# Reordering the normalisation and FFN-operand schedule (`PLAN_NORM`) around the two-slot `rope` pool

A Trainium2 kernel in Tile, reviewed for correctness before it was run.

## The reference

~~~python
import math
import numpy as np
import jax
import jax.numpy as jnp
from jax import lax
D_MODEL = 1024
BATCH = 1
SEQ = 512
DEPTH = 1
HEAD_DIM = 64
ROPE_THETA = 10000.0
NORM_EPS = 1e-6
NEG_INF = -1e30
DIFF_HEADS = 4
DIFF_V_DIM = 2 * HEAD_DIM
DIFF_WIDTH = DIFF_HEADS * DIFF_V_DIM
Q_BLOCK = 128
NSA_HEADS = 8
NSA_KV_GROUPS = 2
NSA_HEADS_PER_GROUP = NSA_HEADS // NSA_KV_GROUPS
NSA_WIDTH = NSA_HEADS * HEAD_DIM
KV_COLS = NSA_KV_GROUPS * HEAD_DIM
CMP_BLOCK = 32
CMP_STRIDE = 16
CMP_HIDDEN = 4 * HEAD_DIM
SLC_BLOCK = 64
SLC_TOPK = 16
WINDOW = 512
NSA_Q_BLOCK = 64
N_BRANCHES = 3
MIX_WIDTH = DIFF_WIDTH + NSA_WIDTH
IN_COLS = 2 * DIFF_HEADS * 2 * HEAD_DIM + DIFF_WIDTH + NSA_WIDTH + 6 * KV_COLS + NSA_HEADS * N_BRANCHES
D_FF = ((8 * D_MODEL + 3 * 256 - 1) // (3 * 256)) * 256
kernel_name = 'hybrid_diffattn_nsa_block'
def rms_norm(x, g):
    xf = x.astype(jnp.float32)
    y = xf * lax.rsqrt(jnp.mean(xf * xf, axis=-1, keepdims=True) + NORM_EPS)
    return (y * g.astype(jnp.float32)).astype(x.dtype)
def rope_tables(S):
    inv = 1.0 / (ROPE_THETA ** (jnp.arange(0, HEAD_DIM, 2, dtype=jnp.float32) / HEAD_DIM))
    ang = jnp.arange(S, dtype=jnp.float32)[:, None] * inv[None, :]
    return jnp.cos(ang), jnp.sin(ang)
def apply_rope(x, cos, sin):
    x1, x2 = jnp.split(x, 2, axis=-1)
    c = cos.astype(x.dtype)
    s = sin.astype(x.dtype)
    return jnp.concatenate([x1 * c - x2 * s, x1 * s + x2 * c], axis=-1)
def masked_softmax(s, mask):
    p = jax.nn.softmax(jnp.where(mask, s, NEG_INF), axis=-1)
    return jnp.where(mask, p, 0.0)
def diff_attention(q, k, v, lam):
    B, H, _, S, d = q.shape
    scale = d ** -0.5
    kpos = jnp.arange(S)
    def block(i):
        s0 = i * Q_BLOCK
        qb = lax.dynamic_slice_in_dim(q, s0, Q_BLOCK, axis=3)
        s = jnp.einsum('bhmqd,bhmkd->bhmqk', qb, k).astype(jnp.float32) * scale
        qpos = s0 + jnp.arange(Q_BLOCK)
        mask = kpos[None, :] <= qpos[:, None]
        p = jax.nn.softmax(jnp.where(mask, s, NEG_INF), axis=-1)
        a = p[:, :, 0] - lam * p[:, :, 1]
        return jnp.einsum('bhqk,bhke->bhqe', a.astype(v.dtype), v)
    o = lax.map(block, jnp.arange(S // Q_BLOCK))
    return o.transpose(1, 0, 3, 2, 4).reshape(B, S, H, v.shape[-1])
def compress_tokens(t, tok_idx, pos, w1, w2):
    blocks = t[:, :, tok_idx] + pos.astype(t.dtype)
    flat = blocks.reshape(blocks.shape[0], blocks.shape[1], blocks.shape[2], -1)
    return jax.nn.silu(flat @ w1) @ w2
def selection_overlap(n_cmp, n_sel):
    c0 = np.arange(n_cmp)[:, None] * CMP_STRIDE
    s0 = np.arange(n_sel)[None, :] * SLC_BLOCK
    ov = np.clip(np.minimum(c0 + CMP_BLOCK, s0 + SLC_BLOCK) - np.maximum(c0, s0), 0, None)
    return (ov / CMP_BLOCK).astype(np.float32)
def nsa_attention(q, kc_tok, vc_tok, ks, vs, kw, vw, gates,
                  k_pos, k_w1, k_w2, v_pos, v_w1, v_w2):
    B, G, Hg, S, d = q.shape
    dt = q.dtype
    scale = d ** -0.5
    QB = NSA_Q_BLOCK
    n_cmp = (S - CMP_BLOCK) // CMP_STRIDE + 1
    n_sel = S // SLC_BLOCK
    top_n = min(SLC_TOPK, n_sel)
    tok_idx = np.arange(n_cmp)[:, None] * CMP_STRIDE + np.arange(CMP_BLOCK)[None, :]
    kc = compress_tokens(kc_tok, tok_idx, k_pos, k_w1, k_w2)
    vc = compress_tokens(vc_tok, tok_idx, v_pos, v_w1, v_w2)
    cmp_end = jnp.asarray(tok_idx[:, -1])
    overlap = jnp.asarray(selection_overlap(n_cmp, n_sel))
    ks_blk = ks.reshape(B, G, n_sel, SLC_BLOCK, d)
    vs_blk = vs.reshape(B, G, n_sel, SLC_BLOCK, d)
    kw_pad = jnp.pad(kw, ((0, 0), (0, 0), (WINDOW, 0), (0, 0)))
    vw_pad = jnp.pad(vw, ((0, 0), (0, 0), (WINDOW, 0), (0, 0)))
    gather_blocks = jax.vmap(jax.vmap(lambda t, i: t[i]))
    blk = jnp.arange(n_sel)
    def block(i):
        s0 = i * QB
        qb = lax.dynamic_slice_in_dim(q, s0, QB, axis=3)
        gb = lax.dynamic_slice_in_dim(gates, s0, QB, axis=3)
        qpos = s0 + jnp.arange(QB)
        sc = jnp.einsum('bghqd,bgnd->bghqn', qb, kc).astype(jnp.float32) * scale
        pc = masked_softmax(sc, cmp_end[None, :] <= qpos[:, None])
        o_cmp = jnp.einsum('bghqn,bgnd->bghqd', pc.astype(dt), vc)
        imp = jnp.einsum('bghqn,nj->bgqj', pc, overlap)
        cur = qpos // SLC_BLOCK
        valid = blk[None, :] * SLC_BLOCK <= qpos[:, None]
        forced = (blk[None, :] == 0) | (blk[None, :] == cur[:, None]) | (blk[None, :] == cur[:, None] - 1)
        imp = jnp.where(forced, jnp.inf, jnp.where(valid, imp, -jnp.inf))
        _, sel = lax.top_k(imp, top_n)
        kg = gather_blocks(ks_blk, sel)
        vg = gather_blocks(vs_blk, sel)
        tpos = sel[..., None] * SLC_BLOCK + jnp.arange(SLC_BLOCK)
        smask = (tpos <= qpos[:, None, None]).reshape(B, G, 1, QB, top_n * SLC_BLOCK)
        ss = jnp.einsum('bghqd,bgqnld->bghqnl', qb, kg).astype(jnp.float32) * scale
        ps = masked_softmax(ss.reshape(B, G, Hg, QB, top_n * SLC_BLOCK), smask)
        o_slc = jnp.einsum('bghqm,bgqmd->bghqd', ps.astype(dt),
                           vg.reshape(B, G, QB, top_n * SLC_BLOCK, d))
        kwb = lax.dynamic_slice_in_dim(kw_pad, s0, WINDOW + QB, axis=2)
        vwb = lax.dynamic_slice_in_dim(vw_pad, s0, WINDOW + QB, axis=2)
        wpos = s0 - WINDOW + jnp.arange(WINDOW + QB)
        wmask = (wpos[None, :] <= qpos[:, None]) & (wpos[None, :] > qpos[:, None] - WINDOW) & (wpos[None, :] >= 0)
        sw = jnp.einsum('bghqd,bgkd->bghqk', qb, kwb).astype(jnp.float32) * scale
        pw = masked_softmax(sw, wmask)
        o_win = jnp.einsum('bghqk,bgkd->bghqd', pw.astype(dt), vwb)
        return gb[..., 0:1] * o_cmp + gb[..., 1:2] * o_slc + gb[..., 2:3] * o_win
    o = lax.map(block, jnp.arange(S // QB))
    return o.transpose(1, 0, 4, 2, 3, 5).reshape(B, S, G * Hg * d)
def hybrid_mixer(h, layer, w_in, lambda_q1, lambda_k1, lambda_q2, lambda_k2, diff_subln,
                 k_cmp_pos, k_cmp_w1, k_cmp_w2, v_cmp_pos, v_cmp_w1, v_cmp_w2, w_out):
    B, S, _ = h.shape
    cos, sin = rope_tables(S)
    proj = h @ w_in
    sizes = [DIFF_HEADS * 2 * HEAD_DIM, DIFF_HEADS * 2 * HEAD_DIM, DIFF_WIDTH, NSA_WIDTH,
             KV_COLS, KV_COLS, KV_COLS, KV_COLS, KV_COLS, KV_COLS, NSA_HEADS * N_BRANCHES]
    dq, dk, dv, nq, kc, vc, ks, vs, kw, vw, gt = jnp.split(
        proj, np.cumsum(sizes)[:-1].tolist(), axis=-1)
    dq = apply_rope(dq.reshape(B, S, DIFF_HEADS, 2, HEAD_DIM).transpose(0, 2, 3, 1, 4), cos, sin)
    dk = apply_rope(dk.reshape(B, S, DIFF_HEADS, 2, HEAD_DIM).transpose(0, 2, 3, 1, 4), cos, sin)
    dv = dv.reshape(B, S, DIFF_HEADS, DIFF_V_DIM).transpose(0, 2, 1, 3)
    lam_init = 0.8 - 0.6 * math.exp(-0.3 * layer)
    f32 = jnp.float32
    lam = (jnp.exp(jnp.sum(lambda_q1.astype(f32) * lambda_k1.astype(f32)))
           - jnp.exp(jnp.sum(lambda_q2.astype(f32) * lambda_k2.astype(f32))) + lam_init)
    o_diff = diff_attention(dq, dk, dv, lam)
    o_diff = (rms_norm(o_diff, diff_subln) * (1.0 - lam_init)).reshape(B, S, DIFF_WIDTH)
    def q_heads(t):
        return t.reshape(B, S, NSA_KV_GROUPS, NSA_HEADS_PER_GROUP, HEAD_DIM).transpose(0, 2, 3, 1, 4)
    def kv_heads(t):
        return t.reshape(B, S, NSA_KV_GROUPS, HEAD_DIM).transpose(0, 2, 1, 3)
    nq = apply_rope(q_heads(nq), cos, sin)
    kc = apply_rope(kv_heads(kc), cos, sin)
    ks = apply_rope(kv_heads(ks), cos, sin)
    kw = apply_rope(kv_heads(kw), cos, sin)
    gates = jax.nn.sigmoid(gt.reshape(B, S, NSA_KV_GROUPS, NSA_HEADS_PER_GROUP, N_BRANCHES)
                           .transpose(0, 2, 3, 1, 4))
    o_nsa = nsa_attention(nq, kc, kv_heads(vc), ks, kv_heads(vs), kw, kv_heads(vw), gates,
                          k_cmp_pos, k_cmp_w1, k_cmp_w2, v_cmp_pos, v_cmp_w1, v_cmp_w2)
    return jnp.concatenate([o_diff, o_nsa], axis=-1) @ w_out
def setup_inputs(seed: int = 0) -> dict:
    key = jax.random.key(seed)
    k = jax.random.split(key, 24)
    L = DEPTH
    def nrm(kk, shape, scale):
        return jax.random.normal(kk, shape, jnp.float32) * scale
    def gain(kk, n):
        return 1.0 + 0.05 * jax.random.normal(kk, (L, n), jnp.float32)
    cmp_in = CMP_BLOCK * HEAD_DIM
    return {
        'x': nrm(k[0], (BATCH, SEQ, D_MODEL), 1.0),
        'attn_pre_norm': gain(k[1], D_MODEL),
        'w_in': nrm(k[2], (L, D_MODEL, IN_COLS), D_MODEL ** -0.5),
        'lambda_q1': nrm(k[3], (L, HEAD_DIM), 0.1),
        'lambda_k1': nrm(k[4], (L, HEAD_DIM), 0.1),
        'lambda_q2': nrm(k[5], (L, HEAD_DIM), 0.1),
        'lambda_k2': nrm(k[6], (L, HEAD_DIM), 0.1),
        'diff_subln': gain(k[7], DIFF_V_DIM),
        'k_cmp_pos': nrm(k[8], (L, CMP_BLOCK, HEAD_DIM), 0.1),
        'k_cmp_w1': nrm(k[9], (L, cmp_in, CMP_HIDDEN), cmp_in ** -0.5),
        'k_cmp_w2': nrm(k[10], (L, CMP_HIDDEN, HEAD_DIM), CMP_HIDDEN ** -0.5),
        'v_cmp_pos': nrm(k[11], (L, CMP_BLOCK, HEAD_DIM), 0.1),
        'v_cmp_w1': nrm(k[12], (L, cmp_in, CMP_HIDDEN), cmp_in ** -0.5),
        'v_cmp_w2': nrm(k[13], (L, CMP_HIDDEN, HEAD_DIM), CMP_HIDDEN ** -0.5),
        'w_out': nrm(k[14], (L, MIX_WIDTH, D_MODEL), MIX_WIDTH ** -0.5),
        'attn_post_norm': gain(k[15], D_MODEL),
        'ffn_pre_norm': gain(k[16], D_MODEL),
        'w_gate': nrm(k[17], (L, D_MODEL, D_FF), D_MODEL ** -0.5),
        'w_up': nrm(k[18], (L, D_MODEL, D_FF), D_MODEL ** -0.5),
        'w_down': nrm(k[19], (L, D_FF, D_MODEL), D_FF ** -0.5),
        'ffn_post_norm': gain(k[20], D_MODEL),
    }
def reference(x, attn_pre_norm, w_in, lambda_q1, lambda_k1, lambda_q2, lambda_k2, diff_subln,
              k_cmp_pos, k_cmp_w1, k_cmp_w2, v_cmp_pos, v_cmp_w1, v_cmp_w2, w_out,
              attn_post_norm, ffn_pre_norm, w_gate, w_up, w_down, ffn_post_norm):
    for l in range(DEPTH):
        h = rms_norm(x, attn_pre_norm[l])
        mix = hybrid_mixer(h, l, w_in[l], lambda_q1[l], lambda_k1[l], lambda_q2[l], lambda_k2[l],
                           diff_subln[l], k_cmp_pos[l], k_cmp_w1[l], k_cmp_w2[l],
                           v_cmp_pos[l], v_cmp_w1[l], v_cmp_w2[l], w_out[l])
        x = x + rms_norm(mix, attn_post_norm[l])
        h = rms_norm(x, ffn_pre_norm[l])
        f = (jax.nn.silu(h @ w_gate[l]) * (h @ w_up[l])) @ w_down[l]
        x = x + rms_norm(f, ffn_post_norm[l])
    return x
_drawn_inputs = setup_inputs
def setup_inputs(seed=0):
    import zlib
    import numpy as np
    out = dict(_drawn_inputs(seed))
    spreads = {}
    factors = {'lambda_q2': 200.0, 'k_cmp_pos': 22.89, 'lambda_q1': 3.63}
    for name, (base, spread) in spreads.items():
        noise = np.random.default_rng([zlib.crc32(name.encode()), seed]).standard_normal(out[name].shape)
        drawn = base * np.exp(spread * noise) if base else spread * noise
        out[name] = jnp.asarray(drawn.astype(out[name].dtype))
    for name, factor in factors.items():
        out[name] = (out[name] * factor).astype(out[name].dtype)
    return out
~~~

## The kernel before

This version deadlocked:

~~~text
DeadlockException: Deadlock detected!
Tile rope_3886 (needed by I-3887, InstActivation from kernel.py::930) is waiting for a slot of tag 'rope' (without tag= or offset=, a tile's tag is its name) of pool 'r' (bufs=2); all of that tag's slots are held by rope_2783, rope_3881.
If the tiles on a line above must be live at the same time, raise bufs= for their tag or give some of them another tag.
  line 1388, in kernel: with tile.TileContext(nc, schedule_with_timeline_sim=True) as tc:
~~~

Parts that the change does not touch are left out, as marked.

~~~python
from contextlib import ExitStack
import numpy as np
import concourse.bass as bass
import concourse.tile as tile
from concourse import mybir
from concourse._compat import with_exitstack
F32 = mybir.dt.float32
F32R = mybir.dt.float32r
BF16 = mybir.dt.bfloat16
AF = mybir.ActivationFunctionType
OP = mybir.AluOpType
AX = mybir.AxisListType
PSUM = bass.MemoryType.PSUM
P = 128
D_MODEL = 1024
SEQ = 512
NT = SEQ // P
NK = D_MODEL // P
HEAD_DIM = 64
HALF = HEAD_DIM // 2
ROPE_THETA = 10000.0
EPS = 1e-6
NEG_INF = -1e30
DIFF_HEADS = 4
NSA_HEADS = 8
GROUPS = 2
HPG = NSA_HEADS // GROUPS
CMP_BLOCK = 32
CMP_STRIDE = 16
NCMP = (SEQ - CMP_BLOCK) // CMP_STRIDE + 1
NPAD = 32
CMP_HIDDEN = 4 * HEAD_DIM
NLH = CMP_BLOCK // 2
D_FF = ((8 * D_MODEL + 3 * 256 - 1) // (3 * 256)) * 256
NF = D_FF // P
LAM_INIT = 0.8 - 0.6 * float(np.exp(0.0))
NVG = 4 * HEAD_DIM + 3 * NSA_HEADS
DQ0, DK0, KCVC, DQ1, DK1, NQ0, KSKW, NQ1 = range(8)
SCALE = HEAD_DIM ** -0.5
WARM = 12
PLAN = """
gc wu xL0 xH0 fL4 fh4 fl4 xL1 xH1 xW1 xL2 xH2 xW2 xL3 xH3 xW3 fL5 fh5 fl5 xL4 xH4 xL5 xH5 xL6 xH6 xL7 xH7 xl0 xl1
xl2 xl3 xl4 xl5 xl6 xl7 F4.0 F4.1 F4.2 F5.0 F5.1 F5.2 xS0 xS1 xS2 xA2 xS3 xA3 xS4 xA4 xS5 xA5 xS6 xA6 xS7 xA7 cL cc
rL0 rL1 rL2 rL3 rs rn rb rM2 rM3 rM0 rM1 lL lM fR4 fR5 CA CW Lv00 Lv01 v0h0 v0l0 v0h1 v0l1 v0p0 v0a0 v0d0 v0p1 v0a1
v0d1 v0p2 v0a2 v0d2 v0p3 v0a3 v0d3 fL0 fh0 fl0 F0.0 F0.1 F0.2 fR0 fL1 fh1 fl1 F1.0 F1.1 F1.2 fR1 pA0 pH0 pL0 pW0 fL2
fh2 fl2 F2.0 F2.1 F2.2 fR2 fL3 fh3 fl3 F3.0 F3.1 F3.2 fR3 pA1 pH1 pL1 pW1 fL6 fh6 fl6 F6.0 F6.1 F6.2 fR6 fL7 fh7 fl7
F7.0 F7.1 F7.2 fR7 pA3 pH3 pL3 pW3 KL1 KP1 K21 KX10 KX11 KX12 KX13 KW10 Kh10 Kl10 Kp10 KW11 Kh11 Kl11 Kp11 KW12 Kh12
Kl12 Kp12 KW13 Kh13 Kl13 Kp13 KO1 KT1 KE1 KG1 KS1 KF1 fL10 fh10 fl10 F10.0 F10.1 F10.2 fR10 fL11 fh11 fl11 F11.0
F11.1 F11.2 fR11 pA5 pH5 pL5 pW5 fL12 fh12 fl12 F12.0 F12.1 F12.2 fR12 fL13 fh13 fl13 F13.0 F13.1 F13.2 fR13 pA6 pH6
pL6 pW6 KL0 KP0 K20 Kt0 KX00 KX01 KX02 KX03 KW00 Kh00 Kl00 Kp00 KW01 Kh01 Kl01 Kp01 KW02 Kh02 Kl02 Kp02 KW03 Kh03
Kl03 Kp03 KO0 KT0 KE0 KG0 KS0 KF0 fL14 fh14 fl14 F14.0 F14.1 F14.2 fR14 fL15 fh15 fl15 F15.0 F15.1 F15.2 fR15 pA7
pH7 pL7 pW7 fL8 fh8 fl8 F8.0 F8.1 F8.2 fR8 fL9 fh9 fl9 F9.0 F9.1 F9.2 fR9 pA4 pH4 pL4 pW4 D0LD N0LD Lg0 Lg1 Lg2 gh0
D0S00 D0X01 D0S01 gh1 gl0 D0S02 gh2 D0X03 D0X00 D0E03 gl1 D0E00 D0S10 D0X02 D0E01 D0X11 D0E02 D0S11 D0X10 gl2 D0E10
D0S12 D0E11 D0X13 D1LD gp0 D0X12 D0E13 D0E12 D0R D0g D0MX0 D0MX3 N0S00 ga0 D0MX1 gp1 Lv10 D0MX2 D0LE N0X00 N0X01
N0E00 gd0 Lv11 N0E01 D0T0 ga1 D0T1 D0H0 gp2 gd1 D0L0 D0H1 D0L1 D0T2 ga2 D0V0 D0H2 gd2 N0SC D0L2 D0V1 N0CX N0CA N0S01
N0CE D0V2 N0CS N0X02 N0S02 D0SQ gp3 N0E02 N0X03 D0O3 N0E03 D0MS ga3 N0S10 D0N1 v1h0 gd3 N0X11 N0S11 N0X10 D0N2 N0X12
N0S12 v1h1 v1l0 N1LD D0N3 N0E12 D0N4 N0X13 N0E10 D1S00 v1l1 N0E11 D0RB N0E13 D1S01 D0ML v1p0 D1X01 D0OH D1X00 D1X02
D1E00 D0OL gt D1E01 D1E02 N0R0 N0R1 N0g0 D1S02 N0CM v1a0 LW0 N0M00 N0PH v1p1 N0M02 D1X03 v1d0 D1E03 N0M01 LW4 N0M03
N2LD N0PL LW1 D1S10 N0g1 v1a1 N0M13 N0T00 D1X11 D1S11 D1X10 N0H00 v1d1 N0T01 N0M12 D1X12 D1E10 D1S12 N0H01 N0L00
N0M10 v1p2 D1E11 N3LD W4h N0L01 D1E12 D1X13 D1E13 W4l N1S00 v1a2 v1p3 D1R LW5 v1d2 D1g N1X00 D1LE N1X01 N1E00 N0M11
N1E01 D1MX0 D1MX3 D1MX1 D1MX2 N0T10 v1a3 W1h N0T02 N0H10 v1d3 N1SC N0H02 N0L10 N1S01 N0V00 N1CX W1l N0L02 N1S02 N1CA
N0TC N1X02 N1CE N1S10 N1X03 N1E02 N0T11 W0a N1X11 LW2 N1E03 N1S11 N1X10 N0V01 N0H11 W0b N1X12 N1S12 N0HC N0L11 N0V02
W0c N1E12 N1X13 N0VC D1T0 N1E10 N2S00 N1CS N1E13 W0d N0T12 N2X00 N1E11 N2SC N2X01 D1H0 N1R0 LW3 N1R1 N2S01 W2a N2CX
N0H12 D1L0 N0V10 N2E00 W2c N0L12 N0V11 N2E01 D1T1 N2CA N2X02 N2S02 N2CE W2b D1H1 N0V12 N2E02 D1L1 N2S10 W2d N0O1
N2X03 D1T2 N2S11 N2X11 D1H2 N1g0 LW6 D1V0 N1CM N2E03 N1M00 N2X12 N1M02 N2X10 N1PH N2S12 N0O2 N2E12 N1M01 D1V1 N2X13
D2LD N2E10 N3S00 N1M03 N2E11 D1L2 N2E13 N3X00 D1V2 N2CS N1PL N3X01 N1T00 D1SQ N2R0 N1T01 N2R1 N1g1 N1H00 N3SC N1M13
N3E00 N1L00 N3S01 N1H01 N1M12 N3E01 N3CX D1MS N1L01 D1O3 N3S02 N1M10 D1N1 N3CA D1N2 N3X02 N1M11 N1T02 N3CE N1TC D1N3
N3X03 N2g0 N1H02 N3S10 N2M00 N1HC N1L02 N2M02 N1V00 N3E03 N3X11 N1T10 N2CM N1VC N3E02 N2M01 N3X10 N3S11 N2PH N1T11
N3CS N2M03 N3X12 N1H10 N1V01 N3S12 N3E10 N1L10 N1H11 N1V02 N2PL N4LD N3E11 N3X13 N2T00 D1N4 D2S00 N1L11 N2H00 N2g1
N3R0 N1T12 N2M13 D2X01 N1V10 N2L00 N1H12 D1RB N3E13 N1L12 N2M12 N1V11 D1ML N3E12 N2T01 N2M10 D2S01 D2X00 N2H01 W3a
N1V12 D2X02 D1OH N2T02 N2L01 N2V00 W3b N1O1 D2E02 N2TC N1O2 N2M11 N2V01 N2HC D2S02 N3R1 D1OL N1OH N2VC D2X03 N5LD
N2T10 N2H02 D2S10 D2E00 N1OL N2L02 N2H10 D2X11 N2V02 D2E01 N2L10 N3g0 N2T11 N3M00 D2E03 D2S11 N3CM N3M02 D2X10 N2T12
N3PH D2X12 D2S12 N2H11 N3M01 D2E12 N2V10 N2L11 N3M03 N2H12 D2X13 N2V11 D2E10 N4S00 N2L12 D2E11 N3PL N3T00 N4X00
D2E13 N4X01 N2V12 N3g1 N3M13 N3T01 N3H00 N4SC N2O1 N3L00 N4S01 N3M12 N3H01 N2O2 N3T02 N4E00 N3M10 N3V00 N3L01 N3H02
N3M11 N4E01 N3L02 N3TC W5h N4S02 N4CX N3HC N4CA N4X02 N3T10 N4CE N3VC D2R N4CS N3H10 N4S10 W5l N4X03 N4E02 N3T11
N3L10 N3V01 N4E03 N4S11 N4X11 N3V02 N3H11 N4X12 N3T12 D2g N3L11 N4S12 D2LE N3H12 W6a N4X10 N3V10 N4E12 N3L12 D3LD
N4E10 N3V11 N4R0 D2MX0 D2MX3 N5S00 N4E11 N3V12 D2MX1 N5SC D2MX2 N3O1 W6b N4X13 D2T0 D2T1 N3O2 N4E13 N4g0 N4M00 N5CX
N4M02 D2H0 N5X00 N5S01 N5CA N5X01 N5E00 N5S02 D2L0 N4M01 D2H1 N3OH N4M03 D2L1 D2T2 N5CE D2V0 N5X03 D2H2 N3OL N5E01
N4T00 D2L2 N5E03 N5S10 N5X02 W3c M0 N4H00 N5X11 N5E02 N5X10 N4L00 W3d N5E10 N5E11 N4R1 N4CM N5CS N4PH N4g1 N5R0
N5S11 N4M13 G0 N4T01 N5X12 N4T02 N4H01 N4M12 D2V1 N5E12 N4L01 M1 N4M10 N4H02 N4PL N4L02 N4M11 N5g0 N5CM N5M00 N5M02
N4T10 G1 N4TC N5M01 D2V2 N4HC N5M03 N5S12 N5PH N4H10 N4T11 N5X13 N6LD N5PL D3S00 D2SQ N4L10 N4V00 W6c N5E13 D3S01
D3X01 N4H11 D2MS D3X00 N5R1 W6d D3E00 N4L11 N4VC N4V01 D2O3 D2N1 D3X02 N5T00 D2N2 N5g1 N4V02 D3E01 N5M13 N4T12 D2N3
D3S02 D3E02 N5M12 N4V10 N4H12 D3X03 N7LD D3S10 N5H00 N5M10 N4L12 D3E03 N4V11 D2N4 D3X11 D3S11 D3X10 N5M11 N4V12
N5L00 D3E10 D3S12 D3E11 D3X12 N5T10 D3X13 D3E12 N6S00 N5H10 N5T01 N6X00 N6SC N6X01 N5H01 N5L10 D2RB D3E13 N5V00
N5L01 N6E00 N5T02 D2ML N4O1 N5TC D3R N5V01 N6CX D2OH D3g N4O2 N5V10 D3LE N5HC N6S01 D2OL N6CA N5H02 N5VC N6X02 N6CE
N6S02 N6E01 D3MX0 N5T11 N5L02 N6E02 N6S10 D3MX3 N5H11 N5V02 N6X11 N6S11 N5L11 N5T12 M2 N6X12 N5H12 N6X10 N6E12 N5L12
N6CS N6E10 N6X03 N6E11 D3MX1 N6E03 D3MX2 N5V11 G2 N6R0 D3T0 N6g0 N6CM N5V12 N6M00 N6PH M3 N6M02 D3H0 N5O1 D3L0 N6M01
N5O2 N6M03 N5OH N6PL N6T00 G3 N5OL M4 N6H00 N6L00 N6T01 G4 N6T02 N6S12 N6H01 D3V0 N6L01 N6H02 N6L02 N7S00 N6X13 D3T1
N6TC N7X00 D3H1 N7X01 N7SC N6E13 D3L1 N6V00 N7CX N7E00 D3T2 N6R1 N7CA N6g1 N6HC N6V01 N6M13 D3V1 D3H2 N7CE N6VC D3L2
N7E01 N6V02 N6M12 D3V2 N7CS N6T12 N6M10 D3SQ N7S01 N6M11 D3O3 D3MS N7X02 N7S02 D3N1 D3N2 N6T10 N7E02 N7X03 N7S10
D3N3 N6H10 M5 D3N4 N7X11 N7E03 N6L10 N7R0 N7X10 N7g0 N7E10 N7CM N7M00 N7PH N7M02 N7E11 N7S11 G5 LW7 N7M01 N6T11
N7X12 N7S12 N6H11 N7M03 M6 N7E12 N6L11 N6H12 N7X13 N7PL N6L12 N7E13 N7R1 N7g1 N7M13 N7T00 G6 N7T01 N7H00 M7 N7M12
N7L00 N7H01 N7M10 N7L01 N7M11 N7T10 G7 W7a N7T02 N7V00 W7c N6V10 N7V01 N6V11 D3RB N7H02 N6V12 D3ML W7b N7H10 N7L02
D3OH W7d N7L10 N7V02 N6O1 N7TC N7T11 N7HC N7V10 N7H11 N7VC N7T12 D3OL N7L11 N7H12 N6O2 N7V11 N7L12 N7V12 N7O1 N7O2
N7OH N7OL
"""
PLAN_NORM = """
gL0 gL1 xL0 xL1 xL2 xL3 wL0 mx02 mx03 mx06 mx07 mx12 mx13 mx16 mx17 mx22 mx23 mx26 mx27 mx32 mx33 mx36 mx37 mS0 sa0
va0 gu0 ra0 re0 mS1 sa1 va1 gu1 ra1 re1 sb0 vb0 rb0 pr00 tr00 pr01 tr01 h0.11 l0.11 h0.12 l0.12 kl00 kl01 sb1 vb1
rb1 pr10 tr10 pr11 tr11 h1.11 l1.11 h1.12 l1.12 kl10 kl11 mS2 sa2 va2 gu2 ra2 re2 wH0 wl0 B1.0 s1.0 B2.0 sx.0 gx.0
sb2 vb2 rb2 pr20 tr20 pr21 tr21 k212 h2.22 l2.22 c2.s1 h2.s1 l2.s1 c2.s2 h2.s2 l2.s2 c2.s3 h2.s3 l2.s3 c2.s4 h2.s4
l2.s4 mS3 sa3 va3 gu3 ra3 re3 wL1 wH1 wl1 B1.1 s1.1 B2.1 sx.1 gx.1 sb3 vb3 rb3 pr30 tr30 pr31 tr31 wL2 wH2 wl2 B1.2
s1.2 B2.2 sx.2 gx.2 uL0 U1.0 U2.0 U3.0 U4.0 He.0 Ve.0 Hb.0 Vb.0 k213 h3.22 l3.22 c3.s1 h3.s1 l3.s1 c3.s2 h3.s2 l3.s2
c3.s3 h3.s3 l3.s3 c3.s4 h3.s4 l3.s4
"""
MIX_A = (0, 1, 4, 5)
MIX_B = (2, 3, 6, 7)
BUFS = {"q": 3, "k": 4, "pt": 2, "c": 2, "o": 3}
LAST = 4
NPAIR = 9
HPV = 200
JOIN = 5
PB = 4
NS = 36
NF4 = 20
NA = 4
WB = (3, 3, 3)
SLOT = 1.43
AHEAD = 3
EARLY = 1
WO_ENG = ("pp",) * 8
MIX_K = ((2, 3, 6, 7),) * 4
@with_exitstack
def hybrid_block_kernel(
    ctx: ExitStack,
    tc: tile.TileContext,
    xT, x, wf, wdv, wvg, wo, wg, wu, wd, kw1, vw1, kw2, vw2, kpos, vpos,
    gcol, grow, lamv, rope, consts, out,
):
    nc = tc.nc
    act, dve, pool, pe = nc.scalar, nc.vector, nc.gpsimd, nc.tensor
    def f32(ap):
        return ap.bitcast(F32)
    cpool = ctx.enter_context(tc.tile_pool(name="const", bufs=1))
    cpool.tile([P, 16], F32, name="cpad")
    wpool = ctx.enter_context(tc.tile_pool(name="weights", bufs=3))
    zpool = ctx.enter_context(tc.tile_pool(name="edge", bufs=1, side="right"))
    zpool.tile([P, 56], F32, name="zpad")
    dram = ctx.enter_context(tc.tile_pool(name="scratch", bufs=1, space=bass.MemoryType.DRAM))
    def load_w(src, w=1024):
        raw = wpool.tile([P, 1024], F32, tag="raw", name="wraw", bufs=WB[0])
        nc.sync.dma_start(raw[:, :w], src)
        return raw
    def to_r(eng, dst, src):
        if eng == "a":
            act.activation(dst, src, AF.Copy)
        elif eng == "p":
            pool.tensor_copy(dst, src)
        else:
            dve.tensor_copy(dst, src)
    def split_w(raw, w=1024, lo_eng=None, hi_eng="a"):
        hi = wpool.tile([P, 1024], F32R, tag="hi", name="whi", bufs=WB[1])
        lo = wpool.tile([P, 1024], F32R, tag="lo", name="wlo", bufs=WB[2])
        to_r(hi_eng, hi[:, :w], raw[:, :w])
        (lo_eng or dve).tensor_tensor(lo[:, :w], raw[:, :w], f32(hi[:, :w]), OP.subtract)
        return hi, lo
    eps = cpool.tile([P, 1], F32, name="eps")
    dve.memset(eps, EPS)
    def rsqrt_mean(outp, ss, scale, tag="h"):
        n = ss.shape[-1]
        v, y, t = (cpool.tile([P, n], F32, tag=f"rr{j}{tag}", name="rr", bufs=2) for j in range(3))
        act.activation(y, ss, AF.Ln, bias=eps, scale=scale)
        dve.tensor_scalar(v, ss, scale, EPS, OP.mult, OP.add)
        act.activation(y, y, AF.Exp, scale=-0.5)
        if n == 1:
            dve.scalar_tensor_tensor(t, y, y, v, OP.mult, OP.mult)
        else:
            dve.tensor_tensor(t, y, y, OP.mult)
            dve.tensor_tensor(t, t, v, OP.mult)
        dve.tensor_scalar(t, t, -0.5, 1.5, OP.mult, OP.add)
        dve.tensor_tensor(outp, y, t, OP.mult)
    S = ctx.enter_context(tc.tile_pool(name="s", bufs=NS, side="left"))
    R = ctx.enter_context(tc.tile_pool(name="r", bufs=2, side="left"))
    tctx = ExitStack()
    U = tctx.enter_context(tc.tile_pool(name="u", bufs=1, side="right"))
    U.tile([P, 32], F32, name="upad")
    T = tctx.enter_context(tc.tile_pool(name="t", bufs=2, side="right"))
    ident = cpool.tile([P, P], F32, name="ident")
    ident_r = T.tile([P, P], F32R, bufs=1, name="ident_r")
    ident_b = T.tile([P, P], BF16, bufs=1, name="ident_b")
    mask_b = T.tile([P, P], BF16, bufs=1, name="mask_b")
    cmask_b = T.tile([P, NT * NPAD], BF16, bufs=1, name="cmask_b")
    sel = U.tile([P, 2 * NPAD], F32, bufs=1, name="sel")
    valid = U.tile([P, 1], F32, bufs=1, name="valid")
    ones = cpool.tile([P, 1], F32, name="ones")
    gc = cpool.tile([P, NK + 1], F32, name="gc")
    rstd = U.tile([P, NT], F32, bufs=1, name="rstd")
    nrstd = U.tile([P, NT], F32, bufs=1, name="nrstd")
    lam = U.tile([P, 1], F32, bufs=1, name="lam")
    gsub = U.tile([P, 1], F32, bufs=1, name="gsub")
    gates = U.tile([P, NT, 3 * NSA_HEADS], F32, bufs=1, name="gates")
    kch = T.tile([P, GROUPS, NPAD], F32R, bufs=1, name="kch")
    kcl = T.tile([P, GROUPS, NPAD], F32R, bufs=1, name="kcl")
    vcs = T.tile([P, GROUPS, HEAD_DIM], F32R, bufs=1, name="vcs")
    PS = ctx.enter_context(tc.tile_pool(name="ps", bufs=8, space=PSUM))
    def sslot(name, dt=F32R):
        return S.tile([P, SEQ], dt, tag="s", name=name)
    TAGS = {"o": BUFS["o"], "c": BUFS["c"], "op": 1}
    def tslot(name, dt=F32, tag="c"):
        return T.tile([P, SEQ], dt, tag=tag, name=name, bufs=TAGS[tag])
    def ps(name, dt=F32):
        return PS.tile([P, SEQ], dt, tag="b", name=name)
    act.preload_act_table_set("natural_log_exp_and_others")
    ops = {}
    def op(name, fn, *a, **k):
        assert name not in ops, name
        ops[name] = lambda: fn(*a, **k)
    xh, xl = [None] * NK, [None] * NK
    raws, fms = {}, {}
    st = {}
    def warm(n):
        if "warm" not in st:
            st["wb"] = tslot("warm", BF16, "c")
            dve.memset(st["wb"], 0.0)
            st["warm"] = ps("warm")
        for j in range(n):
            pe.matmul(st["warm"], st["wb"][:, :P], st["wb"], start=True, stop=True)
    def rope_tile():
        return R.tile([P, 4, SEQ], F32R, tag="rope", name="rope")
    xraws, sqs = [None] * (NK // 2), [None] * NK
    def raw_x(k):
        return f32(xraws[k // 2][:, k % 2])
    def load_x(k):
        if k % 2 == 0:
            xraws[k // 2] = T.tile([P, 2, SEQ], F32R, tag="k", name="xraw", bufs=BUFS["k"])
        nc.sync.dma_start(raw_x(k), xT[:, k])
    def high_x(k):
        xh[k] = sslot(f"xh{k}")
        act.activation(xh[k], raw_x(k), AF.Copy, scale=gc[:, k:k + 1])
    def low_x(k):
        xl[k] = sslot(f"xl{k}")
        dve.scalar_tensor_tensor(xl[k], raw_x(k), gc[:, k:k + 1], f32(xh[k]), OP.mult, OP.subtract)
    def warm_x(k):
        pe.matmul(st["warm"], xh[k][:, :P], xh[k], start=True, stop=True)
    def square_x(k):
        sqs[k] = raw_x(k)
        act.activation(sqs[k], sqs[k], AF.Square)
    def add_x(k):
        dve.tensor_tensor(sqs[k % 2], sqs[k % 2], sqs[k], OP.add)
    op("gc", lambda: nc.sync.dma_start(gc, gcol))
    op("wu", warm, WARM)
    for k in range(NK):
        op(f"xL{k}", load_x, k)
        op(f"xH{k}", high_x, k)
        op(f"xl{k}", low_x, k)
        op(f"xS{k}", square_x, k)
        if k > 1:
            op(f"xA{k}", add_x, k)
        if 0 < k < 4:
            op(f"xW{k}", warm_x, k)
    n2 = GROUPS * NPAD
    hp = P // 2
    zero = U.tile([P, GROUPS], F32, bufs=1, name="zero")
    def load_const():
        st["cst"] = tslot("cst", tag="o")
        nc.sync.dma_start(st["cst"], consts)
    def copy_const():
        cst = st["cst"]
        for t, j in ((ident, 0), (ident_r, 0), (ident_b, 0), (mask_b, 1), (cmask_b, 2)):
            dve.tensor_copy(t, cst[:, j * P:(j + 1) * P])
        dve.tensor_tensor(sel, ident[:, :n2], ident[:, n2:], OP.add)
        for r in (NCMP, n2 + NCMP):
            dve.tensor_tensor(sel, sel, ident[:, r:r + 1].to_broadcast([P, n2]), OP.add)
        dve.tensor_copy(valid, cst[:, 3 * P + 2 * NCMP:3 * P + 2 * NCMP + 1])
        dve.memset(ones, 1.0)
        dve.memset(zero, 0.0)
    op("cL", load_const)
    op("cc", copy_const)
    rp = [None] * 4
    def load_rope(j):
        rp[j] = sslot(("cos", "sin", "ckv", "skv")[j], F32)
        nc.sync.dma_start(rp[j], rope[:, j])
    def row_sums():
        st["ssum"] = ps("ssum")
        for i in range(NT):
            for j in range(2):
                pe.matmul(st["ssum"][:, i:i + 1], sqs[j][:, i * P:(i + 1) * P], ones, start=(j == 0), stop=(j == 1))
    def row_norms():
        rsqrt_mean(rstd, st["ssum"][:, :NT], 1.0 / D_MODEL)
        dve.tensor_scalar_mul(nrstd, rstd, -1.0)
    def row_spread():
        st["rb"] = ps("rb")
        for i in range(NT):
            pe.matmul(st["rb"][:, i * P:(i + 1) * P], rstd[:, i:i + 1].to_broadcast([P, P]), ident, start=True, stop=True)
    def scale_rope(j):
        dve.tensor_tensor(rp[j], st["rb"], rp[j], OP.mult)
    for j in range(4):
        op(f"rL{j}", load_rope, j)
        op(f"rM{j}", scale_rope, j)
    op("rs", row_sums)
    op("rn", row_norms)
    op("rb", row_spread)
    def load_lam():
        st["lv"] = sslot("lv", F32)
        nc.sync.dma_start(st["lv"][:, :4 * HEAD_DIM], lamv.partition_broadcast(P))
    def make_lam():
        lv = st["lv"]
        l2 = U.tile([P, 2], F32, bufs=1, name="l2")
        for j in range(2):
            dve.tensor_tensor(lv[:, 256 + 64 * j:320 + 64 * j], lv[:, 128 * j:128 * j + 64],
                              lv[:, 128 * j + 64:128 * j + 128], OP.mult)
            dve.tensor_reduce(l2[:, j:j + 1], lv[:, 256 + 64 * j:320 + 64 * j], AX.X, OP.add)
        act.activation(l2, l2, AF.Exp)
        dve.tensor_tensor(lam, l2[:, 1:2], l2[:, 0:1], OP.subtract)
        dve.tensor_scalar_add(lam, lam, -LAM_INIT)
        dve.tensor_scalar(gsub, gc[:, NK:NK + 1], 1.0 - LAM_INIT, None, OP.mult)
# ... lines 307 to 310 left out
    def high_fm(m):
        hi = wpool.tile([P, 1024], F32R, tag="hi", name="whi", bufs=WB[1])
        act.activation(hi, raws[m], AF.Copy)
        fms[m] = [hi]
    def low_fm(m):
        lo = wpool.tile([P, 1024], F32R, tag="lo", name="wlo", bufs=WB[2])
# ... lines 317 to 350 left out
    qkd = [dram.tile([4, HALF, 4, SEQ], F32, name=f"qk{pair}") for pair in range(8)]
# ... lines 352 to 361 left out
    dcv = dram.tile([2, GROUPS, HALF, 2, 2, SEQ // 2], F32, name="kcvc")
# ... lines 363 to 382 left out
    def load_q(d, m):
        q = T.tile([P, SEQ], F32R, tag="q", name="qst", bufs=BUFS["q"])
        nc.sync.dma_start(f32(q), d[m].rearrange("d c t -> (d c) t"))
        return q
    def load_k(d, m):
        kk = T.tile([P, 2, SEQ], F32R, tag="k", name="kst", bufs=BUFS["k"])
# ... lines 389 to 393 left out
    def token_major(name, srcs, n, evict):
# ... lines 395 to 400 left out
        def high(c):
            ws[c] = [wpool.tile([P, 1024], F32R, tag=t, name="w" + t, bufs=b) for t, b in (("hi", WB[1]), ("lo", WB[2]))]
# ... lines 403 to 448 left out
    def compress(v, w1, w2, posd, w2cols):
# ... lines 450 to 453 left out
        def load_pos():
            s["pos"] = U.tile([P, NLH], F32, tag="pos", name="pos", bufs=2)
            nc.sync.dma_start(s["pos"], posd.rearrange("(a d) l -> d a l", d=HALF))
        def load_w2():
            s["w2t"] = U.tile([P, 2, w2cols], F32, name=f"w2_{v}", bufs=1)
# ... lines 459 to 480 left out
        def high_w1(c):
            ws[c] = [wpool.tile([P, 1024], F32R, tag=t, name="w" + t, bufs=b) for t, b in (("hi", WB[1]), ("lo", WB[2]))]
# ... lines 483 to 563 left out
    BASE = [0, 4, 7, 9]
    GRP = ((0, 1), (2,), (3,))
    JS = ((0,), (1,), (2, 3))
    def softmax_ops(b, hs, row, pp):
# ... lines 568 to 579 left out
        def top(i):
            nm[i] = U.tile([P, 1], F32, tag="nm", name="nm", bufs=8)
            dve.tensor_reduce(nm[i], sv[i], AX.X, OP.max, negate=True)
        def exps(i):
            pp[i] = T.tile([P, (i + 1) * P], F32, tag=f"p{i}", name="p", bufs=PB)
# ... lines 585 to 613 left out
    def new_pt():
        return [T.tile([P, 10, P], F32R, tag="pt" + n, name="pt" + n, bufs=BUFS["pt"]) for n in "hl"]
# ... lines 616 to 618 left out
    def diff_head(h, qd, kd, dv):
        pp, hs = [{}, {}], {}
        def load():
            hs["l"] = U.tile([P, 2, NT], F32, tag="l", name="l", bufs=DIFF_HEADS)
# ... lines 623 to 631 left out
        def row_eps():
            hs["le"] = U.tile([P, NT], F32, tag="le", name="le", bufs=DIFF_HEADS)
# ... lines 634 to 652 left out
        def norm_in():
            hs["r"] = [U.tile([P, NT], F32, tag=f"dr{j}", name="dr", bufs=DIFF_HEADS) for j in range(4)]
# ... lines 655 to 675 left out
        ops.update(
            SQ=square, O3=weigh, MS=sums,
# ... lines 678 to 681 left out
            ML=lambda: dve.tensor_tensor(hs["sq"], hs["o32"], hs["rb"], OP.mult),
            OH=out_high,
            OL=lambda: pool.tensor_tensor(otl[h], hs["sq"], f32(oth[h]), OP.subtract))
        return ops
    def nsa_head(h, qd, vn):
        g = h // HPG
        pp, hs = [{}, {}], {}
        def load():
            if h % HPG == 0:
                kst[:] = [load_k(qkd[KSKW], 2 * br + g) for br in range(2)]
            hs["l"] = U.tile([P, 3, NT], F32, tag="l3", name="l3", bufs=NSA_HEADS)
# ... lines 693 to 702 left out
        def cmp_top():
            hs["nm"] = U.tile([P, NT], F32, tag="nmc", name="nmc", bufs=4)
            dve.tensor_reduce(hs["nm"], hs["sv"], AX.X, OP.max, negate=True)
        def cmp_add():
            c = T.tile([P, P], F32, tag="pc", name="pc", bufs=2)
# ... lines 708 to 766 left out
        ops.update(
            SC=cmp_scores, CX=cmp_top, CA=cmp_add,
            CE=lambda: act.activation(hs["cv"], hs["cv"], AF.Exp),
            CS=lambda: dve.tensor_reduce(hs["l"][:, 0], hs["cv"][:, :, :NCMP], AX.X, OP.add),
            R0=lambda: rows(0, 2), R1=lambda: rows(2, 3), g0=lambda: gate(0, 2), g1=lambda: gate(2, 3), CM=cmp_mul, PH=lambda: cmp_part(0), PL=lambda: cmp_part(1),
            TC=cmp_trans, HC=cmp_high, VC=cmp_av, O1=out_copy, O2=out_add)
# ... lines 773 to 815 left out
    for k in range(NK):
        op(f"LW{k}", load_o, k)
        eng = WO_ENG[k]
        if k in (1, 4, 5):
            def high_o(k=k, eng=eng):
                wos[k] = [wpool.tile([P, 1024], F32R, tag=t, name="w" + t, bufs=b) for t, b in (("hi", WB[1]), ("lo", WB[2]))]
# ... lines 822 to 839 left out
    A = ctx.enter_context(tc.tile_pool(name="a", bufs=1, side="right", reuse_waits="tile"))
    def f4(name, dt=F32):
        return A.tile([P, D_MODEL], dt, tag="f", name=name, bufs=NF4)
# ... lines 843 to 850 left out
    HS = SEQ // 2
    LOW, TOP = slice(0, HS), slice(HS, SEQ)
    CS = [slice(c * SEQ, (c + 1) * SEQ) for c in range(2)]
    L, H = CS
# ... lines 855 to 863 left out
    x2, kept = [None] * NT, [dram.tile([P, D_MODEL], F32, name=f"kept{i}") for i in range(NT)]
    mixes, mm, uu = [None] * NT, [None] * NT, [None] * NT
    rr, pre, sq, rt, rv = ([None] * NT for _ in range(5))
    cols, used = cpool.tile([P, 8 * 6], F32, name="cols"), [0]
# ... lines 868 to 916 left out
    def operand(name):
        if name in ("s3", "s4"):
            r = rope_tile().rearrange("p a b -> p (a b)")
            hop[name] = (r[:, :D_MODEL], r[:, D_MODEL:])
# ... lines 921 to 946 left out
    def sum_h(i, n):
        d, l = tmp[i], left[i % 2]
        d[n] = sslot(n, F32)
        a, b, op = {"s1": (lambda: trs[i][1], lambda: d["a"], OP.add), "s2": (lambda: d["s1"], lambda: l[:, L], OP.subtract),
                    "s3": (lambda: l[:, L], lambda: d["a"], OP.subtract),
                    "s4": (lambda: l[:, H], lambda: d["s2"], OP.subtract)}[n]
        dve.tensor_tensor(d[n], a(), b(), op)
    W = [{} for _ in range(NF)]
# ... lines 955 to 971 left out
    PARTS = {"a": ("g", "B11", "B21"), "e": ("e", "T1", "T2"), "b": ("u", "T3", "B22"), "d": ("d", "T4", None)}
    def high_ff(f, n):
        w, (src, x0, x1) = W[f], PARTS[n]
        if n == "a" :
            t = [wpool.tile([P, 1024], F32R, tag=t, name="w" + t, bufs=b) for t, b in (("hi", WB[1]), ("lo", WB[2]))]
# ... lines 977 to 989 left out
    BLOCK = {1: ("yz", LOW, "B11", "11"), 2: ("x", LOW, "B21", "12"), 6: ("yz", LOW, "T2", "s2"),
             5: ("yz", TOP, "T1", "s1"), 7: ("yz", LOW, "T3", "s3"), 3: ("yz", TOP, "B22", "s4"),
             4: ("yz", LOW, "T4", "22")}
    def block(f, n):
# ... lines 994 to 1029 left out
    def pair_sums(p, n):
# ... lines 1031 to 1038 left out
        else:
            c = slice(p % 2 * HS, p % 2 * HS + HS)
            if p % 2 == 0:
                s4s[p:p + 2] = [sslot("s4", F32)] * len(s4s[p:p + 2])
            dve.tensor_tensor(s4s[p][:, c], b[:, TOP], s12[p][:, TOP], OP.subtract)
            spill[p] = dram.tile([P, SEQ], F32, name=f"x2_{p}")
            nc.sync.dma_start(spill[p], b)
            if p % 2 or p == NPAIR - 1:
                n = HS * (1 + p % 2)
                d = dram.tile([P, SEQ], F32, name=f"s4_{p}")
# ... lines 1049 to 1058 left out
    def load_a(p):
        o = ops_a[p]
        o["raw"] = load_w(wd[2 * p])
        o["b22"] = wpool.tile([P, 1024], F32, tag="raw", name="wraw", bufs=WB[0])
# ... lines 1063 to 1095 left out
    for i in range(NT):
# ... lines 1097 to 1118 left out
        else:
# ... lines 1120 to 1122 left out
            op(f"l{i}.22", put_low, "22", i, src)
            for n in ("s1", "s2", "s3", "s4"):
                src = lambda i=i, n=n: tmp[i][n]
                op(f"c{i}.{n}", sum_h, i, n)
                op(f"h{i}.{n}", put_high, n, i, src)
                op(f"l{i}.{n}", put_low, n, i, src)
    for f in range(AHEAD):
# ... lines 1130 to 1132 left out
        for n in (1, 2):
            op(f"B{n}.{f}", block, f, n)
        op(f"s1.{f}", snap_1, f)
        op(f"sx.{f}", sum_x, f)
        op(f"gx.{f}", gate_x, f)
    for f in range(EARLY):
        op(f"uL{f}", load_ff, f, "u")
# ... lines 1140 to 1148 left out
    T = 7 * SLOT
# ... lines 1150 to 1234 left out
    def rsqrt_of(ss, tag):
        r = cpool.tile([P, 1], F32, tag="rs" + tag, name="rs", bufs=2)
# ... lines 1237 to 1294 left out
    for i in (2, 3, 0, 1):
        u, x_ = f4("uf"), halves(x2[i])
        uh = halves(u)
        ss = cpool.tile([P, 2], F32, tag="ssc", name="ss", bufs=2)
# ... lines 1299 to 1312 left out
def _rope_tables():
# ... lines 1314 to 1316 left out
    tab = np.tile(tab.transpose(0, 2, 1), (2, P // HALF, 1))
    tab[2, P // 2:], tab[3, P // 2:] = 1.0, 0.0
    return np.ascontiguousarray(tab.transpose(1, 0, 2))
def _consts():
# ... lines 1321 to 1330 left out
    c[:2 * n2, 3 * P:3 * P + n2] = np.tile(np.eye(n2), (2, 1))
    c[:, 3 * P + n2] = r >= CMP_BLOCK - 1
    return c
def _layout(inp):
# ... lines 1335 to 1342 left out
    H = HEAD_DIM
# ... lines 1344 to 1378 left out
def kernel(**inputs):
# ... lines 1380 to 1383 left out
    for name, a in _layout(inputs).items():
        arrays[f"in_{name}"] = a
        args.append(nc.dram_tensor(f"in_{name}", a.shape, mybir.dt.from_np(a.dtype), kind="ExternalInput").ap())
    o = nc.dram_tensor("out_0", (SEQ, D_MODEL), F32, kind="ExternalOutput").ap()
# ... lines 1388 to 1392 left out
~~~

## The change

The schedule string `PLAN_NORM` sets the order in which the mixer output is summed, normalised, transposed and split into high/low FFN operands. The change places the row-block 3 group (`mS3 sa3 va3 gu3 ra3 re3`) directly after the transposes of row block 2, ahead of the operand construction for block 2. The older `rope` tile can then be finished with before the operands `s3` and `s4` ask for both slots of pool `r`. No arithmetic, tile shape or buffer count changes.

~~~diff
--- before.py
+++ after.py
@@ -97,10 +97,10 @@
 PLAN_NORM = """
 gL0 gL1 xL0 xL1 xL2 xL3 wL0 mx02 mx03 mx06 mx07 mx12 mx13 mx16 mx17 mx22 mx23 mx26 mx27 mx32 mx33 mx36 mx37 mS0 sa0
 va0 gu0 ra0 re0 mS1 sa1 va1 gu1 ra1 re1 sb0 vb0 rb0 pr00 tr00 pr01 tr01 h0.11 l0.11 h0.12 l0.12 kl00 kl01 sb1 vb1
 rb1 pr10 tr10 pr11 tr11 h1.11 l1.11 h1.12 l1.12 kl10 kl11 mS2 sa2 va2 gu2 ra2 re2 wH0 wl0 B1.0 s1.0 B2.0 sx.0 gx.0
-sb2 vb2 rb2 pr20 tr20 pr21 tr21 k212 h2.22 l2.22 c2.s1 h2.s1 l2.s1 c2.s2 h2.s2 l2.s2 c2.s3 h2.s3 l2.s3 c2.s4 h2.s4
-l2.s4 mS3 sa3 va3 gu3 ra3 re3 wL1 wH1 wl1 B1.1 s1.1 B2.1 sx.1 gx.1 sb3 vb3 rb3 pr30 tr30 pr31 tr31 wL2 wH2 wl2 B1.2
+sb2 vb2 rb2 pr20 tr20 pr21 tr21 mS3 sa3 va3 gu3 ra3 re3 k212 h2.22 l2.22 c2.s1 h2.s1 l2.s1 c2.s2 h2.s2 l2.s2 c2.s3
+h2.s3 l2.s3 c2.s4 h2.s4 l2.s4 wL1 wH1 wl1 B1.1 s1.1 B2.1 sx.1 gx.1 sb3 vb3 rb3 pr30 tr30 pr31 tr31 wL2 wH2 wl2 B1.2
 s1.2 B2.2 sx.2 gx.2 uL0 U1.0 U2.0 U3.0 U4.0 He.0 Ve.0 Hb.0 Vb.0 k213 h3.22 l3.22 c3.s1 h3.s1 l3.s1 c3.s2 h3.s2 l3.s2
 c3.s3 h3.s3 l3.s3 c3.s4 h3.s4 l3.s4
 """
 MIX_A = (0, 1, 4, 5)
~~~

## The check

The check is the build for the chip, then a run in the instruction-level simulator with its race detector on. The run must end, and the outputs must be finite and agree with the reference within bounds. The ways it can end:

A. it passes
B. a data race: two accesses to the same memory (SBUF, PSUM or DRAM) that nothing orders, a PSUM bank conflict among them
C. a semaphore race: a wait that different increments can meet, or an increment or clear that is not ordered with a wait and can change what the wait sees
D. deadlock or hang: instructions wait on each other for ever, whether the build finds the cycle, the simulator stops, or the run times out
E. NaN or inf turns up in an output or on the way
F. wrong values: finite, but they differ from the reference by more than the check allows
G. a read of memory that was never written or still holds another tile's data, or an access out of bounds
H. the build refuses the kernel: no space, an operand or instruction that the hardware rules do not allow, or a check of the builder such as low-precision accumulation
I. the chip stops the program with an error

## The review, before the run

**Scope of the edit.** Only one string changes. Six names, `mS3 sa3 va3 gu3 ra3 re3`, move from after `l2.s4` to before `k212`. Every name in the two edited lines occurs exactly once before and after, so no op is dropped or run twice.

**The `rope` slots (the reported deadlock).** `R` has `bufs=2`. In this phase `operand` calls `rope_tile()` once for `s3` and once for `s4`. Each result is cut into `r[:, :D_MODEL]` and `r[:, D_MODEL:]`, a high and a low half of 1024 columns out of 4*512 = 2048, so the shape fits.

The tool message shows `rope_2783` and `rope_3881` holding the slots while `rope_3886` waits at an Activation. The ids 3881 and 3886 fit `s3` and `s4` at `h2.s3` and `h2.s4`. Id 2783 is about 1100 earlier, which puts it in the later part of `PLAN`, where the `M*` and `G*` ops build mixer partials.

One slot was already free for `s3`, so the fix needs only `rope_2783` to have its last access ahead of `h2.s4`. A [P, 4, 512] tile holds four 512-column mixer pieces. The natural last reader is the sum `mS3`, or another op in its group if the sum is made in place. Readers among the `mx*` ops already precede `h2.s4` in the old order and would not explain the hold. After the move the demand is one free slot for `s3` and the freed one for `s4`, two in total.

**Least trusted place.** The `G*` and `mS*` bodies are left out. If block 3's residual also lived in that rope tile, its last readers would be `sb3`, `pr30` or `pr31`. Those still come after `l2.s4`, and the same deadlock would return. Moving exactly the group through `re3` fits a tile that ends at the sum or the residual.

**PSUM.** There are eight banks of tag `b`. The `mx` ops probably fill two banks per row block, eight in all, before `mS0`. The moved group releases block 3's pair earlier. Block 2's transposed banks wait slightly longer, and no new bank is requested in between. `B1.1` and `tr30` come after both groups in both orders, so this is safe or better.

**`f` slots (NF4 = 20).** If the five operands outside `rope` take two `f` tiles each, they use ten. The moved group now asks for its temporaries before `22`, `s1` and `s2` ask for theirs. At `sb3` the live set is the same as before. A shortage of `f` slots beyond the old stopping point cannot be excluded, because the old build never got that far.

**`s` slots.** `sum_h` takes `sslot(n)` for `s1` to `s4`. By then `mx` has consumed the projected weights and head outputs, so the 36 slots should be ample.

**Small tiles.** `rsqrt_mean` and `rsqrt_of` use bufs=2. The relative order `ra2`, `rb2`, `ra3`, `rb3` is unchanged.

**Data dependences.** `c2.*` reads `trs[2]`, `left[0]` and `tmp[2]`. The moved group works on block 3's mixer sum and residual. The visible code shows no value passing between the two groups, so the swap does not alter results. `sb3` still follows `re3`, and `c3.*` still follows `tr31`.

**Engine order.** `mS3` needs the `mx3*` matmuls, which are all issued before `mS0`. The move therefore makes no engine wait on later work.

**Races, semaphores, build rules.** Tile generates the waits from tile accesses. Trace and pool allocation got through in the old build, since it failed only over a slot. No operand or dtype changes.

**Numerics.** Every operation and its inputs are the same. The remaining risk is an older fault hidden behind the deadlock, such as rounding of partials held in an F32R tile.

Chances: A 0.64, B 0.02, C 0.01, D 0.23, E 0.01, F 0.04, G 0.02, H 0.02, I 0.01.

Forecast: A.

## The result

The version passed the check.

## Why

**What the two runs decide.** The version before failed in the build with rope tiles short of slots. The version after passed, and the two differ only in where `mS3 sa3 va3 gu3 ra3 re3` stands in `PLAN_NORM`. The move is therefore what removed the deadlock, and `bufs=2` for pool `r` is enough in this order.

**The `rope` slots.** By their numbers, the order in the code is `rope_2783`, then `rope_3881`, then `rope_3886`. The first two hold the slots, and the third waits at its first write, I-3887, an activation at line 930.

Line 930 lies in the left-out lines just after the opening of `operand`, where `s3` and `s4` each take `r = rope_tile()`. The numbers fit `h2.s3` and `h2.s4`. Between 3881 and 3886 stand four numbers. `c2.s4` takes two of them, one for `d[n] = sslot(n, F32)` and one for its `tensor_tensor`, which leaves one instruction each for the high and low halves of `s3`. This is a fit, because those bodies are left out.

`s3` had a free slot, so only `rope_2783` had to be given back before `s4`. With the moved group ahead of `k212`, it is.

**Why the move changes no value.** The block 2 chain keeps its own order: `c2.s1` before `c2.s2`, which reads `d["s1"]`, and `c2.s2` before `c2.s4`, which reads `d["s2"]`. Its other visible inputs are `trs[2]`, `left[0]` and `d["a"]`. The first two have names that go with `tr20 tr21` and `kl00 kl01`, both still ahead. The op that makes `d["a"]` is left out, but no block 2 op changes its place relative to another. The moved group stays after every `mx3*` and before `sb3`. No name is lost or doubled.

**Other storage.** The order `ra2`, `rb2`, `ra3`, `rb3` is unchanged, so any `bufs=2` small tiles that those ops take rotate as before. The move can change which `f`, `s` and PSUM tiles are live together. The pass shows that `NF4 = 20`, `NS = 36` and the eight banks suffice, including in the part the earlier build never completed.

**Slips that would break it (not run).** Moving the group to a point after `wL1` would most likely leave the reported wait in place. Placing `mS3` before `mx37` would, going by the names, sum an unfinished product. Placing `sb3` ahead of `re3` would take block 3's second stage before its first.

**Not settled.** Which instruction last touches `rope_2783` is not visible, nor which of the six moved names releases it. A later place in the plan is also not a full explanation by itself, since Tile may run ready work of another engine first. Something must have kept that last access from being ready, or behind the waiter, in the old order. The left-out lines would show what.

## On a chip

The pass does not show how ScalarE's tables behave on silicon: the Trainium skill's page "ScalarE: Activation LUTs" measures `exp` up to 165 ULP off, and `rsqrt_mean` starts from `Ln` and `Exp` before its correction step. Whether the new order gains or costs time on a chip rests on nothing shown.

## The review in hindsight

The forecast was right. The deciding step was "One slot was already free for `s3`, so the fix needs only `rope_2783` to have its last access ahead of `h2.s4`." It turned the tool message into a count of one slot. The review then narrowed the search for the last reader by excluding the `mx*` readers, which already came earlier in the old order. That left the moved group likely but not certain, since `sb3`, `pr30` and `pr31` stayed open, as the review said.

One gap is real. The review treats a last reader that comes later in the plan as enough to hold the slot. Tile can run ready work of another engine out of that order, so the cycle also needed a reason why the reader could not run. The review did not look for one. The result did not depend on it here. The claims about block 3's PSUM pair and the `f` count of ten remain estimates from names. The pass confirms that space sufficed, not the counts.

## What to carry to other kernels

When a build reports a slot deadlock, list the holders and the waiter in code order and ask which one holder must end before the waiter's first write. Finishing with the oldest holder earlier can cure it without more buffers, as it did here with two slots. After such a move, check that each moved step still follows its producers and precedes its consumers, and recount the other pools, because the earlier build stopped before proving the rest.
